# A change to a kernel

A Trainium2 kernel in Tile for eight cores. Each change is traced through the code before it is run; then its result is given, and at the end why.

## The inputs

From the reference program:

~~~python
D_MODEL = 1024
BATCH = 1
SEQ = 256
DEPTH = 2
GLA_HEADS = 4
GLA_KEY = D_MODEL // 2
GLA_VAL = D_MODEL
GLA_DK = GLA_KEY // GLA_HEADS
GLA_DV = GLA_VAL // GLA_HEADS
GLA_GATE_RANK = 16
GLA_TAU = 16.0
GLA_CHUNK = 64
GLA_SPLITS = (GLA_KEY, GLA_KEY, GLA_VAL, GLA_VAL, GLA_GATE_RANK)
GLA_COLS = 2 * GLA_KEY + 2 * GLA_VAL + GLA_GATE_RANK
RWKV_DIM = D_MODEL // 2
RWKV_HEAD = 64
RWKV_HEADS = RWKV_DIM // RWKV_HEAD
RWKV_DECAY_RANK = 64
RWKV_A_RANK = 64
RWKV_G_RANK = 128
RWKV_SPLITS = (RWKV_DIM, RWKV_DECAY_RANK, RWKV_DIM, RWKV_DIM, RWKV_A_RANK, RWKV_G_RANK)
RWKV_COLS = 3 * RWKV_DIM + RWKV_DECAY_RANK + RWKV_A_RANK + RWKV_G_RANK
RWKV_LN_EPS = 64e-5
N_IN = GLA_COLS + RWKV_COLS + 2 * D_MODEL
FFN_DIM = ((8 * D_MODEL // 3 + 255) // 256) * 256
N_EXPERTS = 8
MOE_TOP_K = 2
MOE_FFN = 7 * D_MODEL // 2
N_DENSE = (DEPTH + 1) // 2
N_MOE = DEPTH // 2
NORM_EPS = 1e-6
kernel_name = 'hybrid_gla_rwkv7_moe_adaln'
~~~

The reference program's inputs, by name, type and shape, before any split over the cores:

~~~text
x: bfloat16 [1, 256, 1024]
c: bfloat16 [1, 1024]
w_ada: bfloat16 [2, 1024, 6144]
b_ada: bfloat16 [2, 6144]
ln1_g: bfloat16 [2, 1024]
ln2_g: bfloat16 [2, 1024]
w_in: bfloat16 [2, 1024, 6928]
gla_alpha_up: bfloat16 [2, 16, 512]
gla_alpha_b: bfloat16 [2, 512]
gla_norm_g: bfloat16 [2, 1024]
gla_w_o: bfloat16 [2, 1024, 1024]
rwkv_mu: bfloat16 [2, 1792]
rwkv_w0: bfloat16 [2, 512]
rwkv_w2: bfloat16 [2, 64, 512]
rwkv_a0: bfloat16 [2, 512]
rwkv_a2: bfloat16 [2, 64, 512]
rwkv_g2: bfloat16 [2, 128, 512]
rwkv_k_k: bfloat16 [2, 512]
rwkv_k_a: bfloat16 [2, 512]
rwkv_r_k: bfloat16 [2, 8, 64]
rwkv_lnx_g: bfloat16 [2, 512]
rwkv_lnx_b: bfloat16 [2, 512]
rwkv_w_o: bfloat16 [2, 512, 1024]
w_out: bfloat16 [2, 1024, 1024]
ffn_w1: bfloat16 [1, 1024, 2816]
ffn_w3: bfloat16 [1, 1024, 2816]
ffn_w2: bfloat16 [1, 2816, 1024]
moe_router: bfloat16 [1, 1024, 8]
moe_w1: bfloat16 [1, 8, 1024, 3584]
moe_w3: bfloat16 [1, 8, 1024, 3584]
moe_w2: bfloat16 [1, 8, 3584, 1024]
lnf_g: bfloat16 [1024]
~~~

## The kernel

This version passes the check below. Parts that the changes do not touch are left out, as marked.

~~~python
import math
from concourse import mybir, bass
from concourse.masks import make_identity
from concourse.kernels.custom_comms import mesh
A = mybir.AluOpType
F = mybir.ActivationFunctionType
BF = mybir.dt.bfloat16
F32 = mybir.dt.float32
HF = mybir.dt.float16
X = mybir.AxisListType.X
G8 = [list(range(8))]
ALL = ("core_a", "core_b", "hbm")
KAP = 0.5 * math.exp(-0.5)
NM = 10
H0 = 16
# ... lines 16 to 30 left out
def kernel(tc, ins, outs):
    nc = tc.nc
    V, S, P, D, Q = nc.vector, nc.scalar, nc.gpsimd, nc.sync, nc.tensor
# ... lines 34 to 38 left out
    cst = tc.sbuf_pool(name="cst", bufs=1)
# ... lines 40 to 42 left out
    with cst as cst, wts as wts, act as act, psp as psp:
        cnt = [0]
        def ps(tag="ps"):
            cnt[0] += 1
            return psp.tile([128, 512], F32, name=f"ps{cnt[0]}", tag=tag, bufs=5 if tag == "ps" else 3)
        CLS = ((64, "s64", 16), (256, "s256", 10), (512, "s512", 18), (1024, "s1k", 16), (2048, "s2k", 5), (4096, "s4k", 5))
        GCLS = ((256, "g256", 2), (512, "g512", 12), (1024, "g1k", 14))
        def at(shape, dt, name, bufs=1, cls=CLS):
            n = math.prod(shape[1:]) * (4 if dt == F32 else 2)
            cnt[0] += 1
            for lim, tag, b in cls:
                if n <= lim:
                    return act.tile(shape, dt, name=f"{name}_{cnt[0]}", tag=tag, bufs=b)
        def gt(shape, dt, name):
            return at(shape, dt, name, cls=GCLS)
        with tc.manual_schedule(engines={mybir.EngineType.Activation, mybir.EngineType.PE}):
            ident = cst.tile([128, 128], BF, name="ident")
            make_identity(nc, ident[:])
            mhalf = cst.tile([128, 2], F32, name="mhalf")
            V.memset(mhalf[:], -0.5)
            ones_f = cst.tile([128, 64], F32, name="ones_f")
            V.memset(ones_f[:], 1.0)
            identf = cst.tile([128, 128], F32, name="identf")
            V.tensor_copy(identf[:], ident[:])
            ones_b = cst.tile([128, 128], BF, name="ones_b")
            V.memset(ones_b[:], 1.0)
            k8 = cst.tile([8, 128], BF, name="k8")
            V.memset(k8[:], 1.0 / 1024.0)
            c64 = cst.tile([64, 64], BF, name="c64")
# ... lines 72 to 103 left out
            ones8 = cst.tile([8, 128], F32, name="ones8")
            V.memset(ones8[:], 1.0 / 256.0)
            oh = cst.tile([8, 1], F32, name="oh")
            V.tensor_copy(oh[:], prb[:, bass.ds(vpid, 1)])
            V.tensor_scalar(out=sel8[:], in0=ones8[:], scalar1=oh[:, 0:1], scalar2=None, op0=A.mult)
            def after(x, y, sync=True):
                c = mybir.DependencyClass.Sync if sync else mybir.DependencyClass.NoSync
                tc.add_manual_dep(x.ins, y.ins.name, mybir.DependencyInfo(c, mybir.DependencyReason.DATA), reason="order")
            xtok = act.tile([128, 2, 128], BF, name="xtok")
            vrs = [cst.tile([128, 128], BF, name=f"vr{i}") for i in range(3)]
# ... lines 114 to 118 left out
            def vload(g, name, src, n, w=128, c0=0, new=True, eng=None):
                if new:
                    row[name] = (g, nrow[g])
                    nrow[g] += n
                r = row[name][1]
# ... lines 124 to 129 stand in the diff
            vload(0, "ln1", ins["ln1_g"][:, :], 2, eng=S)
            MU = [("rk", [(0, True, 64), (576, True, 64)]), ("vw", [(1088, True, 64), (512, False, 64)]), ("ad", [(1600, False, 64)]),
                  ("gd", [(1664, False, 128)])]
            for nm, parts in MU:
                c0 = 0
                for i, (o, dyn, w) in enumerate(parts):
                    sl = bass.ds(ppid * 64 + o, w) if dyn else slice(o, o + w)
                    vload(1, "mu" + nm, ins["rwkv_mu"][:, sl], 2, w, c0, i == 0)
# ... lines 138 to 155 stand in the diff
                    i = D.dma_start(out=dst, in_=src)
                    if issued:
                        after(i, issued[-1], False)
# ... lines 159 to 165 stand in the diff
            ada_r = {}
            def ada_q(ss):
                def mk(s_):
                    def f():
                        if wada[0] is None:
                            wada[0] = wts.tile([128, 8, 2, 128], BF, name="wada0", tag="moe", bufs=NM)
                        return wada[0][:, :, s_, :], ins["w_ada"][0].rearrange("(k p) c -> p k c", p=128)[:, :, bass.ds(spid * 128 + s_ * 1024, 128)]
                    return f
                queue.extend(mk(s_) for s_ in ss)
            def ada_block_q(l, i, base, n):
                def mk(h):
                    def f():
                        if (l, i) not in ada_r:
                            ada_r[l, i] = wts.tile([128, 8, 128 * n], BF, name=f"wadr{l}{i}", tag="moe", bufs=NM)
                        return ada_r[l, i][:, 4 * h:4 * h + 4, :], ins["w_ada"][l].rearrange("(k p) c -> p k c", p=128)[:, 4 * h:4 * h + 4, bass.ds(spid * 128 * (4 if l == 0 else 6) + base, 128 * n)]
                    return f
                queue.extend([mk(0), mk(1)])
            def small_q():
                queue.append(lambda: (vrs[2][0:6, :], ins["b_ada"][1].rearrange("(s c) -> s c", s=6)[:, bass.ds(spid * 128, 128)]))
                queue.append(lambda: (vrs[2][6:7, :], ins["lnf_g"][:].unsqueeze(0)))
# ... lines 186 to 192 left out
            WB = ("ga", "gb", "pg", "vg", "kg", "q")
# ... lines 194 to 204 left out
            LW = {"w2": ([64, 64], lambda l: ins["rwkv_w2"][l]), "a2": ([64, 64], lambda l: ins["rwkv_a2"][l]),
# ... lines 206 to 209 left out
            def lw_q(l, names):
                def mk(nm):
                    def f():
                        shp, src = LW[nm]
                        lw[l][nm] = wts.tile(shp, BF, name=f"{nm}{l}", tag=nm, bufs=2)
# ... lines 215 to 219 left out
            def ffn_q():
                def one(nm):
                    def f(h):
                        def g():
                            if nm not in fw:
                                fw[nm] = wts.tile([128, 8, 352], BF, name="f" + nm, tag="moe", bufs=NM)
# ... lines 226 to 237 left out
            def moe_src(n, fc, i):
                k0, kn = i * 8 // MSUB, 8 // MSUB
                if n == "w2":
                    src = ins["moe_w2"][0, 0][fc * 512:(fc + 1) * 512, :].rearrange("(f p) c -> p f c", p=128)
# ... lines 242 to 246 left out
            def moe_q(fc):
                def mk(n, i):
                    def f():
                        if (n, fc) not in mw:
                            mw[n, fc] = moe_tile(n, fc)
                        sl, src = moe_src(n, fc, i)
                        return mw[n, fc][:, sl, :], src
# ... lines 254 to 258 left out
            lw_q(0, ("w2", "a2", "g2", "aup"))
            win_q(0, WA[4:])
            FREE = len(queue)
            win_q(0, WB)
            ada_block_q(0, 0, 2048, 4)
            small_q()
            lw_q(0, ("wo", "rwo", "wout"))
# ... lines 266 to 271 stand in the diff
            ada_block_q(1, 1, 384, 3)
            lw_q(1, ("wo", "rwo", "wout"))
            N2 = len(queue) - FREE - N0 - N1
# ... lines 275 to 277 left out
            pump(FREE)
            tabs = []
            def columns(g):
                n = nrow[g]
                pv = ps()
                Q.matmul(pv[:, 0:n], lhsT=vrs[g][:n, :], rhs=ident[:n, :n], start=True, stop=True)
                vec = cst.tile([128, n], F32, name=f"vec{g}")
                V.tensor_copy(vec[:], pv[:, 0:n])
                hlf = cst.tile([128, n], F32, name=f"hlf{g}")
                V.tensor_scalar(out=hlf[:], in0=vec[:], scalar1=0.5, scalar2=None, op0=A.mult)
                t = {"vec": vec, "hlf": hlf}
                if g == 1:
                    t["omv"] = cst.tile([128, n], F32, name="omv")
                    V.tensor_scalar(out=t["omv"][:], in0=vec[:], scalar1=-1.0, scalar2=1.0, op0=A.mult, op1=A.add)
# ... lines 292 to 294 left out
            def vc(name, l=0, n=128, t="vec", a=0):
                g, r = row[name]
                return tabs[g][t][a:n, r + l:r + l + 1]
# ... lines 298 to 302 left out
            V.scalar_tensor_tensor(out=cact[:], in0=cth[:], scalar=1.0, in1=tabs[0]["hlf"][:, 0:8], op0=A.add, op1=A.mult)
# ... lines 304 to 310 left out
            def adaln_rest(l):
# ... lines 312 to 317 left out
                mo = cst.tile([128, nb], F32, name=f"mo{l}")
                V.tensor_copy(mo[:], pm[:, 0:nb])
                moA = cst.tile([128, 8, nb], F32, name=f"moA{l}")
                allgather(moA[:], mo[:], "R p f -> S p R f")
                g, r = row[f"bada{l}"]
                mv = moA[:].rearrange("p r s -> p (r s)").rearrange("p (s b) -> p s b", b=8)[:, :, bass.ds(vpid, 1)].rearrange("p s o -> p (s o)")
                V.tensor_tensor(out=mod[:, l, s0:6], in0=mv, in1=tabs[g]["vec"][:, r + s0:r + 6], op=A.add)
            gp = cst.tile([128, 4], F32, name="gp")
            gh = cst.tile([128, 4], F32, name="gh")
            def gains(l, i):
                s_, nm = ((1, "ln1"), (4, "ln2"))[i]
                V.scalar_tensor_tensor(out=gp[:, 2 * l + i:2 * l + i + 1], in0=mod[:, l, s_:s_ + 1], scalar=1.0, in1=vc(nm, l), op0=A.add, op1=A.mult)
# ... lines 330 to 332 left out
            for t in range(2):
                Q.matmul(pxt[:, t * 128:(t + 1) * 128], lhsT=xtok[:, t, :], rhs=ident[:], start=True, stop=True)
# ... lines 335 to 346 stand in the diff
                V.tensor_copy(ss[:], p1[0:1, 0:256])
                ss8 = at([8, 256], BF, "ss8", 2)
# ... lines 349 to 354 stand in the diff
                S.activation(out=rs[:], in_=lg[:], func=F.Exp, scale=-0.5)
                return rs
            hT = [act.tile([128, 8, 272], HF, name="hT")] * 2
            for h in hT[:1]:
                V.memset(h[:, :, H0 - 1:H0], 0.0)
            def normed(l, which, dt=BF):
# ... lines 361 to 363 left out
                P.tensor_scalar(out=xg[:], in0=xT_cur[0][:], scalar1=gp[:, i:i + 1], scalar2=None, op0=A.mult)
                xs = at([128, 256], F32, "xs", 2)
                V.tensor_tensor(out=xs[:], in0=xg[:], in1=rs[:], op=A.mult)
                hm = at([128, 256], HF, "hm", 2)
                sh = mod[:, l, 3 * which:3 * which + 1]
# ... lines 369 to 374 stand in the diff
            def chunks(t):
                return t.rearrange("p (c t) -> p c t", t=64)
            def mixer(l):
                w, d = win[l], lw[l]
                _, hm, _ = normed(l, 0)
                h = hT[0]
                allgather(h[:, :, H0:H0 + 256], hm[:], "R p f -> S p R f")
                S.preload_act_table_set(EXP_SET)
                if l == 0:
                    columns(1)
                    for i in range(2):
                        V.tensor_scalar(out=rkb[i][:], in0=ones_b[:64, :64], scalar1=vc("r_k", i, 64), scalar2=None, op0=A.mult)
                def proj(c0, M):
                    p = ps()
                    first = None
                    for k in range(8):
# ... lines 391 to 402 stand in the diff
                    return t
                def shifted(o, p, t, nm, a, b):
                    V.scalar_tensor_tensor(out=o, in0=p[a:b, 0:256], scalar=vc("mu" + nm, l, b, "vec", a), in1=t[a:b, :], op0=A.mult, op1=A.add)
                p_rk, first = proj(0, 128)
                if l == 0:
                    pump(N0 + len(WA), first)
                else:
                    pump(NMX, first)
                t = shift_tmp(p_rk, "rk", 128)
                kT = at([64, 256], F32, "kT")
                shifted(kT[:], p_rk, t, "rk", 64, 128)
                sqk = at([64, 256], BF, "sqk")
                S.activation(out=sqk[:], in_=kT[:], func=F.Square, scale=vc("k_k", l, 64))
                rT = at([64, 256], F32, "rT")
                p_vw, _ = proj(128, 128)
                t2 = shift_tmp(p_vw, "vw", 128)
                vw = at([128, 256], HF, "vw")
                shifted(vw[:], p_vw, t2, "vw", 0, 128)
                vb = vw[0:64, :]
                twd = at([64, 256], HF, "twd")
                S.activation(out=twd[:], in_=vw[64:128, :], func=F.Tanh)
                p_ad, _ = proj(384, 80)
                t3 = shift_tmp(p_ad, "ad", 64)
                pss = ps()
                for j in range(2):
                    Q.matmul(pss[:, j:j + 1], lhsT=sqk[:, ts(j)], rhs=ones_b[:64, 0:1], start=True, stop=True)
                ssm = at([128, 2], F32, "ssm")
                V.tensor_scalar(out=ssm[:], in0=pss[:, 0:2], scalar1=1e-24, scalar2=None, op0=A.max)
                inv = at([128, 2], F32, "inv")
                P.tensor_tensor(out=inv[:], in0=ssm[:], in1=mhalf[:], op=A.pow)
                dgi = at([128, 2, 128], F32, "dgi")
# ... lines 434 to 436 left out
                S.activation(out=thw[:], in_=pz[:64, 0:256], func=F.Tanh, scale=0.5, bias=vc("w0", l, 64, "hlf"))
                d1 = at([64, 256], F32, "d1")
# ... lines 439 to 464 stand in the diff
                def seg(ap):
                    return ap.rearrange("p (j c) t -> p j c t", j=2)
                def arv(a_):
# ... lines 468 to 476 stand in the diff
                P.tensor_scalar(out=kf[:], in0=tha[:], scalar1=vc("k_a", l, 64, "hlf"), scalar2=vc("k_a", l, 64, "omh"), op0=A.mult, op1=A.add)
# ... lines 478 to 487 stand in the diff
                for j in range(2):
                    Q.matmul(pA[:, 256 + j * 128:384 + j * 128], lhsT=AR[:, j, 0, :], rhs=bh[:, ts(j)], start=True, stop=True)
                Y = at([128, 2, 128], HF, "Y")
# ... lines 491 to 501 stand in the diff
                S.activation(out=tga[:], in_=p_gab[:, 0:256], func=F.Tanh, scale=0.5)
                tgb = gt([128, 256], F32, "tgb")
# ... lines 504 to 528 stand in the diff
                    V.scalar_tensor_tensor(out=sil[:], in0=thp[:], scalar=1.0, in1=p_g[:, 0:256], op0=A.add, op1=A.mult)
                    lz = gt([128, 256], F32, "lz")
                    S.activation(out=lz[:], in_=ez[:], func=F.Ln, bias=1.0)
                    la = gt([128, 256], F32, "la")
                    P.tensor_tensor(out=la[:], in0=mnz[:], in1=lz[:], op=A.subtract)
                    bc = gt([128, 256], F32, "bc")
                    V.tensor_tensor_scan(out=bc[:], data0=smask[:], data1=la[:], initial=0.0, op0=A.mult, op1=A.add)
                    G["bc"] = bc
                def g2():
                    eb = gt([128, 256], F32, "eb")
                    S.activation(out=eb[:], in_=G["bc"][:], func=F.Exp, scale=1.0 / 16.0)
                    ieb = gt([128, 256], F32, "ieb")
                    S.activation(out=ieb[:], in_=G["bc"][:], func=F.Exp, scale=-1.0 / 16.0)
                    ke = gt([128, 256], BF, "ke")
                    V.tensor_tensor(out=ke[:], in0=G["p_kq"][:, 0:256], in1=ieb[:], op=A.mult)
                    kd = gt([128, 256], BF, "kd")
                    ebl = chunks(eb[:])[:, :, 63:64].to_broadcast([128, 4, 64])
                    P.tensor_tensor(out=chunks(kd[:]), in0=chunks(ke[:]), in1=ebl, op=A.mult)
                    qe = gt([128, 256], BF, "qe")
                    V.scalar_tensor_tensor(out=qe[:], in0=G["p_kq"][:, 256:512], scalar=128 ** -0.5, in1=eb[:], op0=A.mult, op1=A.mult)
                    G.update(eb=eb, ke=ke, kd=kd, qe=qe)
                def g3():
                    pat = ps("pg")
# ... lines 552 to 555 left out
                    pvk = ps("pg")
                    for j in range(2):
                        Q.matmul(pvk[:, ts(j)], lhsT=vgT[:, ts(j)], rhs=ident[:], start=True, stop=True)
                    for j in range(2):
                        Q.matmul(pvk[:, 256 + j * 128:384 + j * 128], lhsT=G["kd"][:, ts(j)], rhs=ident[:], start=True, stop=True)
                    vk = gt([128, 4, 128], HF, "vk")
                    S.activation(out=vk[:].rearrange("p a t -> p (a t)"), in_=pvk[:], func=F.Copy)
                    G.update(att=att, vk=vk)
                def g4(n):
                    vk = G["vk"]
                    if n == 0:
                        G["pkv"] = [ps("pg"), ps("pg")]
                        for m in (0, 2, 1):
                            sl = slice(64 * (m % 2), 64 * (m % 2) + 64)
                            Q.matmul(G["pkv"][m % 2][:, m // 2 * 128:m // 2 * 128 + 128], lhsT=vk[sl, 2 + m // 2, :], rhs=vk[sl, m // 2, :], start=True, stop=True)
                    pkv = G["pkv"][n % 2][:, n // 2 * 128:n // 2 * 128 + 128]
                    gn = gt([128, 128], F32, "gS")
                    if n == 0:
                        V.tensor_copy(gn[:], pkv)
                    else:
# ... lines 576 to 582 stand in the diff
                    pO = ps("pg")
                    for j in range(2):
                        Q.matmul(pO[:, ts(j)], lhsT=G["vk"][:, j, :], rhs=G["att"][:, j, :], start=True, stop=False)
                        for hf_ in range(2):
                            n = 2 * j + hf_
                            if n:
                                Q.matmul(pO[:, n * 64:n * 64 + 64], lhsT=G[n][:], rhs=G["qe"][:, n * 64:n * 64 + 64], start=False, stop=hf_ == 1)
                    S.activation(out=sqo[:], in_=pO[:, 0:256], func=F.Square)
                    po1 = ps("pg")
                    Q.matmul(po1[0:1, 0:256], lhsT=ones_b[:, 0:1], rhs=sqo[:], start=True, stop=True)
                    sso = gt([1, 256], BF, "sso")
                    V.tensor_copy(sso[:], po1[0:1, 0:256])
                    sso8 = gt([8, 256], BF, "sso8")
                    allgather(sso8[:], sso[:], "R p f -> S (R p) f")
                    og = gt([128, 256], F32, "og")
                    V.scalar_tensor_tensor(out=og[:], in0=pO[:, 0:256], scalar=vc("gng", l, 128, "hlf"), in1=sil[:], op0=A.mult, op1=A.mult)
                    G.update(og=og, sso8=sso8)
                def g6():
                    po2 = ps("pg")
                    Q.matmul(po2[:, 0:256], lhsT=sel8[:], rhs=G["sso8"][:], start=True, stop=True)
# ... lines 603 to 617 left out
                def e1():
# ... lines 619 to 623 left out
                    for j in range(2):
                        Q.matmul(pbk[:, j * 128:j * 128 + 64], lhsT=bbar[:, ts(j)], rhs=ident[:64, :64], start=True, stop=True)
                        Q.matmul(pbk[:, j * 128 + 64:j * 128 + 128], lhsT=kbar[:, ts(j)], rhs=ident[:64, :64], start=True, stop=True)
                    BK = at([128, 2, 2, 64], HF, "BK")
                    S.activation(out=BK[:].rearrange("p j a t -> p (j a t)"), in_=pbk[:, 0:256], func=F.Copy)
                    E["BK"] = BK
                def e2():
                    pA2 = ps()
                    for j in range(2):
                        Q.matmul(pA2[:, ts(j)], lhsT=bh[:, ts(j)], rhs=AR[:, j, 1, :], start=True, stop=True)
                        Q.matmul(pA2[:, 256 + j * 128:384 + j * 128], lhsT=kh[:, ts(j)], rhs=AR[:, j, 1, :], start=True, stop=True)
                    E["RbT"] = at([128, 2, 128], HF, "RbT")
                    V.tensor_tensor(out=E["RbT"][:], in0=halves(pA2[:, 0:256]), in1=minc[:], op=A.mult)
                    E["RkT"] = at([128, 2, 128], HF, "RkT")
                    V.tensor_tensor(out=E["RkT"][:], in0=halves(pA2[:, 256:512]), in1=minc[:], op=A.mult)
                def e3():
                    rkk = at([64, 256], HF, "rkk")
                    P.tensor_tensor(out=rkk[:], in0=rT[:], in1=kp[:], op=A.mult)
                    pbn = ps()
                    Q.matmul(pbn[:64, 0:256], lhsT=rkb[l][:], rhs=rkk[:], start=True, stop=True)
                    bon = at([64, 256], F32, "bon")
                    V.tensor_tensor(out=bon[:], in0=pbn[:64, 0:256], in1=vb, op=A.mult)
# ... lines 646 to 651 stand in the diff
                        Q.matmul(pR[:, j * 128:j * 128 + 64], lhsT=AR[:, j, 0, :], rhs=ident[:64, :64], start=True, stop=True)
                        Q.matmul(pR[:, j * 128 + 64:j * 128 + 128], lhsT=AkT[:, j, :], rhs=Vc[:, j, :], start=True, stop=True)
# ... lines 654 to 663 stand in the diff
                YX = [(Y, Xm)]
                def square(i):
                    Y, Xm = YX[i]
# ... lines 667 to 669 left out
                    if i < 4:
                        for j in range(2):
                            Q.matmul(pq[:, ts(j)], lhsT=Y[:, j, :], rhs=Xm[:, j, :], start=True, stop=True)
                    Yn, Xn = at([128, 2, 128], HF, "Y"), None
                    S.activation(out=Yn[:].rearrange("p j t -> p (j t)"), in_=pq[:, 256:512], func=F.Copy)
# ... lines 675 to 678 left out
                def apply(i):
                    pr_ = ps()
                    for j in range(2):
                        Q.matmul(pr_[:, ts(j)], lhsT=YX[i][0][:, j, :], rhs=E["R"][:, ts(j)], start=True, stop=True)
                    Rn = at([128, 256], HF, "R")
# ... lines 684 to 700 stand in the diff
                apply(3)
                e3()
# ... lines 703 to 710 stand in the diff
                pQ = ps()
                for j in range(2):
                    Q.matmul(pQ[:64, ts(j)], lhsT=Rv[:, j, 0, :], rhs=RbT[:, j, :], start=True, stop=True)
                pH = [ps(), ps()]
                for n in (0, 2, 1):
                    j, o = n // 2, 64 * (n % 2)
                    sl = slice(o, o + 64)
                    pe = pH[n % 2][:64, j * 128:j * 128 + 64]
                    Q.matmul(pe, lhsT=BK[sl, j, 0, :], rhs=Rv[sl, j, 1, :], start=True, stop=False)
                    Q.matmul(pe, lhsT=BK[sl, j, 1, :], rhs=Vc[sl, j, :], start=False, stop=True)
                    if n:
                        Q.matmul(pH[n % 2][:64, j * 128 + 64:j * 128 + 128], lhsT=Rv[sl, j, 0, :], rhs=BK[sl, j, 0, :], start=True, stop=True)
                Sb = [None] * 4
                Sb[1] = at([64, 64], HF, "Sb")
                S.activation(out=Sb[1][:], in_=pH[0][:64, 0:64], func=F.Copy)
                Gm = at([64, 2, 64], HF, "Gm")
                Hs = at([64, 2, 64], F32, "Hs")
                for n in (1, 2):
# ... lines 729 to 735 stand in the diff
                    pS = ps()
                    Q.matmul(pS[:64, 0:64], lhsT=Gm[:, n - 1, :], rhs=Sb[n][:], start=True, stop=True)
                    Sb[n + 1] = at([64, 64], HF, "Sb")
                    V.tensor_tensor(out=Sb[n + 1][:], in0=pS[:64, 0:64], in1=Hs[:, n - 1, :], op=A.add)
                sqy = at([64, 256], BF, "sqy")
                pY = ps()
                for j in range(2):
                    Q.matmul(pY[:64, ts(j)], lhsT=Rv[:, j, 1, :], rhs=RbT[:, j, :], start=True, stop=False)
                    Q.matmul(pY[:64, ts(j)], lhsT=Vc[:, j, :], rhs=RkT[:, j, :], start=False, stop=False)
                    for hf_ in range(2):
# ... lines 746 to 755 stand in the diff
                S.activation(out=rsd[:], in_=lnv[:], func=F.Exp, scale=-0.5)
                y1 = at([64, 256], F32, "y1")
                V.scalar_tensor_tensor(out=y1[:], in0=pY[:64, 0:256], scalar=vc("lnx_g", l, 64), in1=rsd[:], op0=A.mult, op1=A.mult)
                y2 = at([64, 256], F32, "y2")
                V.tensor_tensor(out=y2[:], in0=y1[:], in1=E["bl"][:], op=A.add)
                ub = at([64, 256], HF, "ub")
# ... lines 762 to 773 stand in the diff
                ma = at([128, 256], F32, "ma")
                V.scalar_tensor_tensor(out=ma[:], in0=tga[:], scalar=1.0, in1=pya[:, 0:256], op0=A.add, op1=A.mult)
                pyb = ps()
                for k in range(4):
                    Q.matmul(pyb[:, 0:256], lhsT=d["rwo"][:, k, :], rhs=ubA[:, k, :], start=k == 0, stop=k == 3)
                mb = at([128, 256], F32, "mb")
                V.scalar_tensor_tensor(out=mb[:], in0=tgb[:], scalar=1.0, in1=pyb[:, 0:256], op0=A.add, op1=A.mult)
                mg = at([128, 256], HF, "mg")
# ... lines 782 to 787 stand in the diff
                xn = at([128, 256], F32, "xT", 2)
                V.scalar_tensor_tensor(out=xn[:], in0=pxo[:, 0:256], scalar=gh[:, 2 * l:2 * l + 1], in1=xT_cur[0][:], op0=A.mult, op1=A.add)
                xT_cur[0] = xn
            def ffn(l):
                _, hm, _ = normed(l, 1)
                h = hT[1]
                allgather(h[:, :, H0:H0 + 256], hm[:], "R p f -> S p R f")
                S.preload_act_table_set(EXP_SET)
                acs = []
                first = None
                for j, (m0, M) in enumerate(MT):
                    p1, p3 = ps(), ps()
                    for pp, nm in ((p1, "w1"), (p3, "w3")):
                        for k in range(8):
# ... lines 802 to 808 stand in the diff
                    V.scalar_tensor_tensor(out=u[:M], in0=th[:M], scalar=1.0, in1=p1[:M, 0:256], op0=A.add, op1=A.mult)
# ... lines 810 to 817 stand in the diff
                        Q.matmul(p[:, 0:256], lhsT=fw["w2"][:M, j, k, :], rhs=acs[j][:M, k, :], start=j == 0 and k == 0, stop=j == 2 and k == 7)
                xn = at([128, 256], F32, "xT", 2)
                V.scalar_tensor_tensor(out=xn[:], in0=p[:, 0:256], scalar=mod[:, l, 5:6], in1=xT_cur[0][:], op0=A.mult, op1=A.add)
                xT_cur[0] = xn
            W = 128
            def moe(l):
                xs, hm, sh = normed(l, 1)
                S.preload_act_table_set(EXP_SET)
                pump(len(queue), None)
                hf = at([128, 256], F32, "hf")
                V.tensor_scalar(out=hf[:], in0=xs[:], scalar1=sh, scalar2=None, op0=A.add)
                rtf = cst.tile([128, 8], F32, name="rtf")
# ... lines 830 to 836 left out
                allgather(lgA[:], lgp[:], "R p f -> S p R f")
                pt = ps()
                for t in range(2):
                    Q.matmul(pt[:, t * 128:(t + 1) * 128], lhsT=hm[:, t * 128:(t + 1) * 128], rhs=ident[:], start=True, stop=True)
# ... lines 841 to 847 stand in the diff
                for t in range(2):
                    V.max(out=mx[:, t, :], in_=lg[:, t * 8:(t + 1) * 8])
                le = at([128, 2], F32, "le")
# ... lines 851 to 861 left out
                V.tensor_scalar(out=den[:], in0=ee[:, 0, :], scalar1=1.0, scalar2=None, op0=A.add)
# ... lines 863 to 882 left out
                def experts(st, weights):
                    s0 = st * W
                    heT = at([128, 8, W], HF, "heT")
                    for q4 in range(2):
                        pg = ps()
# ... lines 888 to 924 left out
                    for q2 in range(4):
# ... lines 926 to 929 left out
                        dst = part[:, 2 * q2:2 * q2 + 2, :].rearrange("p m s -> p (m s)")
# ... lines 931 to 941 left out
                for r in range(8):
                    Q.matmul(px[:, 0:256], lhsT=ident[:], rhs=got[:, r, :], start=r == 0, stop=r == 7)
                xn = at([128, 256], F32, "xT", 2)
                V.scalar_tensor_tensor(out=xn[:], in0=px[:, 0:256], scalar=mod[:, l, 5:6], in1=xT_cur[0][:], op0=A.mult, op1=A.add)
# ... lines 946 to 959 left out
            V.scalar_tensor_tensor(out=yf[:], in0=xT_cur[0][:], scalar=vc("lnf", 0), in1=rs[:], op0=A.mult, op1=A.mult)
            pf = ps()
            for t in range(2):
# ... lines 963 to 969 stand in the diff
~~~

## The check

Each version is built for the chip and then run in the instruction-level simulator with its race detector on. The run must end, and the outputs must be finite and agree with the reference within bounds. A version can fail by a data race, a semaphore race, a deadlock, NaN or inf, wrong values, a read of memory that it has not written, or a refusal by the build. The simulator fills memory that was never written with NaN and refuses most reads of bytes that still belong to an earlier tile. Tile gives a tile its slot at its first write; tiles of one tag take their slots in the order in which the code first writes them, while other ready work may be reordered; a deadlock over slots is found when the kernel is built.

## Change 1, to the kernel above

~~~diff
--- before.py
+++ after.py
@@ -124,6 +124,7 @@
                 (eng or P).dma_start(out=vrs[g][r:r + n, c0:c0 + w], in_=src)
             def bada(g, l, q, eng):
                 vload(g, f"bada{l}", ins["b_ada"][l].rearrange("(s c) -> s c", s=6)[:, bass.ds(q * 128, 128)], 6, eng=eng)
+            S.preload_act_table_set("exp_and_others")
             vload(0, "c", ins["c"][0].rearrange("(k p) -> k p", p=128), 8, eng=D)
             D.dma_start(out=xtok[:], in_=ins["x"][0].rearrange("(t p) d -> p t d", p=128))
             bada(0, 0, apid, S)
@@ -138,18 +139,19 @@
                     c0 += w
             for nm in ("k_k", "w0", "a0"):
                 vload(1, nm, ins["rwkv_" + nm][:, :], 2, 64)
-            for nm in ("k_a", "lnx_g", "lnx_b"):
-                vload(1, nm, ins["rwkv_" + nm][:, :], 2, 64, eng=S)
-            vload(1, "r_k", ins["rwkv_r_k"][:, 0, :], 2, 64, eng=S)
-            vload(1, "alb", ins["gla_alpha_b"][:, :], 2, eng=S)
-            vload(1, "gng", ins["gla_norm_g"][:, :], 2, eng=S)
-            vload(1, "ln2", ins["ln2_g"][:, :], 2, eng=S)
+            def late_loads():
+                for nm in ("k_a", "lnx_g", "lnx_b"):
+                    vload(1, nm, ins["rwkv_" + nm][:, :], 2, 64, eng=S)
+                vload(1, "r_k", ins["rwkv_r_k"][:, 0, :], 2, 64, eng=S)
+                vload(1, "alb", ins["gla_alpha_b"][:, :], 2, eng=S)
+                vload(1, "gng", ins["gla_norm_g"][:, :], 2, eng=S)
+                vload(1, "ln2", ins["ln2_g"][:, :], 2, eng=S)
             row["bada1"], row["lnf"] = (2, 0), (2, 6)
             nrow[2] = 7
             rtb = cst.tile([128, 8], BF, name="rtb")
             queue = []
             issued = []
-            DEPTH = 3
+            DEPTH = 4
             def pump(n, gate=None):
                 for _ in range(min(n, len(queue))):
                     dst, src = queue.pop(0)()
@@ -159,7 +161,7 @@
                     if gate is not None:
                         after(i, gate)
                         gate = None
-                    if len(issued) >= DEPTH and len(issued) >= FREE:
+                    if len(issued) >= DEPTH:
                         after(i, issued[-DEPTH])
                     issued.append(i)
             wada = [None, None]
@@ -266,6 +268,7 @@
             ffn_q()
             N0 = len(queue) - FREE
             win_q(1, WA + WB)
+            NWB = 4
             N1 = len(queue) - FREE - N0
             lw_q(1, ("w2", "a2", "g2", "aup"))
             ada_block_q(1, 0, 0, 3)
@@ -335,12 +338,17 @@
             xT = at([128, 256], F32, "xT", 2)
             V.tensor_copy(xT[:], pxt[:, 0:256])
             LN_SET, EXP_SET = "natural_log_exp_and_others", "exp_and_others"
-            def allgather(dst, src, pat, sizes=None):
-                mesh.tile_mesh_allgather_device(tc, dst, src, pat, sizes, replica_groups=G8)
+            def allgather(dst, src, pat, sizes=None, stream=None):
+                mesh.tile_mesh_allgather_device(tc, dst, src, pat, sizes, replica_groups=G8, stream=stream)
+            first_norm = [0]
+            NW = 14
             def rstd(xT, nm):
                 sq = at([128, 256], BF, "sq", 2)
                 S.activation(out=sq[:], in_=xT[:], func=F.Square)
                 S.preload_act_table_set(LN_SET)
+                if first_norm:
+                    first_norm.pop()
+                    late_loads()
                 p1 = ps()
                 Q.matmul(p1[0:1, 0:256], lhsT=ones_b[:, 0:1], rhs=sq[:], start=True, stop=True)
                 ss = at([1, 256], BF, "ss", 2)
@@ -349,6 +357,7 @@
                 allgather(ss8[:], ss[:], "R p f -> S (R p) f")
                 p2 = ps()
                 Q.matmul(p2[:, 0:256], lhsT=k8[:], rhs=ss8[:], start=True, stop=True)
+                warm(NW)
                 lg = at([128, 256], F32, "lnms", 2)
                 S.activation(out=lg[:], in_=p2[:, 0:256], func=F.Ln, bias=eps6[:, 0:1])
                 rs = at([128, 256], F32, "rs", 2)
@@ -369,6 +378,12 @@
                 V.tensor_scalar(out=hm[:], in0=xs[:], scalar1=sh, scalar2=None, op0=A.add)
                 return xs, hm, sh
             xT_cur = [xT]
+            wz = cst.tile([128, 256], BF, name="wz")
+            V.memset(wz[:], 0.0)
+            def warm(n):
+                p = ps()
+                for _ in range(n):
+                    Q.matmul(p[:, 0:256], lhsT=ident[:], rhs=wz[:], start=True, stop=True)
             ts = lambda j: slice(j * 128, (j + 1) * 128)
             def halves(t):
                 return t.rearrange("p (j t) -> p j t", j=2)
@@ -391,12 +406,10 @@
                         i = Q.matmul(p[:M, 0:257], lhsT=w[:, k, c0:c0 + M], rhs=h[:, k, H0 - 1:H0 + 256], start=k == 0, stop=k == 7)
                         first = first or i
                     return p, first
-                def gproj(*cs):
-                    p = ps("pg")
-                    for a_, c0 in enumerate(cs):
-                        for k in range(8):
-                            i = Q.matmul(p[:, a_ * 256:a_ * 256 + 256], lhsT=w[:, k, c0:c0 + 128], rhs=h[:, k, H0:H0 + 256], start=k == 0, stop=k == 7)
-                    return p, i
+                def gproj(p, a_, c0):
+                    for k in range(8):
+                        i = Q.matmul(p[:, a_ * 256:a_ * 256 + 256], lhsT=w[:, k, c0:c0 + 128], rhs=h[:, k, H0:H0 + 256], start=k == 0, stop=k == 7)
+                    return i
                 def shift_tmp(p, nm, M):
                     t = at([128, 256], F32, "shtmp")
                     S.activation(out=t[:M], in_=p[:M, 1:257], func=F.Identity, scale=vc("mu" + nm, l, M, "omv"))
@@ -439,26 +452,27 @@
                 V.tensor_scalar(out=d1[:], in0=thw[:], scalar1=1.0, scalar2=None, op0=A.add)
                 cl = at([64, 256], F32, "cl")
                 V.tensor_tensor_scan(out=cl[:], data0=smask[:64, :], data1=d1[:], initial=0.0, op0=A.mult, op1=A.add)
+                adb = at([64, 256], HF, "adb")
+                shifted(adb[:], p_ad, t3, "ad", 0, 64)
+                pza = ps()
+                Q.matmul(pza[:64, 0:256], lhsT=d["a2"][:], rhs=adb[:], start=True, stop=True)
+                tha = at([64, 256], F32, "tha")
+                S.activation(out=tha[:], in_=pza[:64, 0:256], func=F.Tanh, scale=0.5, bias=vc("a0", l, 64, "hlf"))
+                pab = gt([16, 256], HF, "pab")
+                S.activation(out=pab[:], in_=p_ad[64:80, 1:257], func=F.Copy)
                 LamX = at([64, 4, 65], F32, "LamX")
                 V.memset(LamX[:, :, 0:1], 1.0)
                 Lam, Lamp = LamX[:, :, 1:65], LamX[:, :, 0:64]
                 S.activation(out=Lam, in_=chunks(cl[:]), func=F.Exp, scale=-KAP)
                 iLam = at([64, 256], F32, "iLam")
                 S.activation(out=iLam[:], in_=cl[:], func=F.Exp, scale=KAP)
-                for j in range(2):
-                    V.tensor_scalar(out=dgi[:, j, :], in0=identf[:], scalar1=inv[:, j:j + 1], scalar2=None, op0=A.mult)
-                adb = at([64, 256], HF, "adb")
-                shifted(adb[:], p_ad, t3, "ad", 0, 64)
-                pab = gt([16, 256], HF, "pab")
-                S.activation(out=pab[:], in_=p_ad[64:80, 1:257], func=F.Copy)
+                V.tensor_tensor(out=dgi[:], in0=identf[:].unsqueeze(1).to_broadcast([128, 2, 128]),
+                                in1=inv[:].unsqueeze(2).to_broadcast([128, 2, 128]), op=A.mult)
                 p_gd, _ = proj(256, 128)
                 pin = ps()
                 for j in range(2):
                     Q.matmul(pin[:64, ts(j)], lhsT=ones_f[:], rhs=dgi[:, j, :], start=True, stop=True)
-                pza = ps()
-                Q.matmul(pza[:64, 0:256], lhsT=d["a2"][:], rhs=adb[:], start=True, stop=True)
-                tha = at([64, 256], F32, "tha")
-                S.activation(out=tha[:], in_=pza[:64, 0:256], func=F.Tanh, scale=0.5, bias=vc("a0", l, 64, "hlf"))
+                t4 = shift_tmp(p_gd, "gd", 128)
                 kkn = at([64, 256], F32, "kkn")
                 V.scalar_tensor_tensor(out=kkn[:], in0=kT[:], scalar=vc("k_k", l, 64), in1=pin[:64, 0:256], op0=A.mult, op1=A.mult)
                 AR = at([64, 2, 2, 128], BF, "AR")
@@ -468,9 +482,9 @@
                     return AR[:, :, a_, :].rearrange("p j (c t) -> p j c t", c=2)
                 V.scalar_tensor_tensor(out=arv(0), in0=seg(chunks(kkn[:])), scalar=-1.0, in1=seg(Lamp), op0=A.mult, op1=A.mult)
                 av = at([64, 256], F32, "av")
-                V.tensor_scalar(out=av[:], in0=tha[:], scalar1=0.5, scalar2=0.5, op0=A.mult, op1=A.add)
+                P.tensor_scalar(out=av[:], in0=tha[:], scalar1=0.5, scalar2=0.5, op0=A.mult, op1=A.add)
                 ai = at([64, 256], F32, "ai")
-                V.tensor_tensor(out=ai[:], in0=av[:], in1=iLam[:], op=A.mult)
+                P.tensor_tensor(out=ai[:], in0=av[:], in1=iLam[:], op=A.mult)
                 bh = at([64, 256], BF, "bh")
                 V.tensor_tensor(out=bh[:], in0=kkn[:], in1=ai[:], op=A.mult)
                 kf = at([64, 256], F32, "kf")
@@ -478,10 +492,13 @@
                 kp = at([64, 256], F32, "kp")
                 P.tensor_tensor(out=kp[:], in0=kT[:], in1=kf[:], op=A.mult)
                 kh = at([64, 256], BF, "kh")
-                t4 = shift_tmp(p_gd, "gd", 128)
                 pz2 = ps("pg")
                 Q.matmul(pz2[:, 0:256], lhsT=d["aup"][:], rhs=pab[:], start=True, stop=True)
-                p_gab, _ = gproj(1024, 1152)
+                p_gab = ps("pg")
+                gproj(p_gab, 0, 1024)
+                azb = gt([128, 256], F32, "azb")
+                S.activation(out=azb[:], in_=pz2[:, 0:256], func=F.Abs, bias=vc("alb", l))
+                gproj(p_gab, 1, 1152)
                 pA = ps()
                 for j in range(2):
                     Q.matmul(pA[:, j * 128:(j + 1) * 128], lhsT=bh[:, ts(j)], rhs=AR[:, j, 0, :], start=True, stop=True)
@@ -491,11 +508,9 @@
                 V.tensor_tensor(out=Y[:], in0=halves(pA[:, 0:256]), in1=mstr[:], op=A.mult)
                 Xm = at([128, 2, 128], HF, "Xm")
                 V.tensor_tensor(out=Xm[:], in0=halves(pA[:, 256:512]), in1=mlow[:], op=A.mult)
-                V.scalar_tensor_tensor(out=kh[:], in0=kp[:], scalar=1.0 / 64.0, in1=iLam[:], op0=A.mult, op1=A.mult)
                 gdT = at([128, 256], F32, "gdT")
                 shifted(gdT[:], p_gd, t4, "gd", 0, 128)
-                azb = gt([128, 256], F32, "azb")
-                S.activation(out=azb[:], in_=pz2[:, 0:256], func=F.Abs, bias=vc("alb", l))
+                V.scalar_tensor_tensor(out=kh[:], in0=kp[:], scalar=1.0 / 64.0, in1=iLam[:], op0=A.mult, op1=A.mult)
                 mnz = gt([128, 256], F32, "mnz")
                 V.tensor_scalar(out=mnz[:], in0=pz2[:, 0:256], scalar1=vc("alb", l), scalar2=0.0, op0=A.add, op1=A.min)
                 tga = gt([128, 256], F32, "tga")
@@ -504,25 +519,18 @@
                 S.activation(out=tgb[:], in_=p_gab[:, 256:512], func=F.Tanh, scale=0.5)
                 ez = gt([128, 256], F32, "ez")
                 S.activation(out=ez[:], in_=azb[:], func=F.Exp, scale=-1.0)
+                p_g = ps("pg")
+                gproj(p_g, 0, 896)
                 thg = at([128, 256], F32, "thg")
-                S.activation(out=thg[:], in_=gdT[:], func=F.Tanh, scale=0.5)
-                p_g, _ = gproj(896, 768)
+                thp = gt([128, 256], F32, "thp")
+                vgT = gt([128, 256], HF, "vgT")
+                sil = gt([128, 256], F32, "sil")
+                sg = at([128, 256], HF, "sg")
                 pvc = ps()
                 for j in range(2):
                     Q.matmul(pvc[:, j * 64:(j + 1) * 64], lhsT=vb[:, ts(j)], rhs=cen[:], start=True, stop=True)
                 Vc = at([128, 2, 64], HF, "Vc")
                 V.tensor_copy(Vc[:], halves(pvc[:, 0:128]))
-                thp = gt([128, 256], F32, "thp")
-                S.activation(out=thp[:], in_=p_g[:, 0:256], func=F.Tanh, scale=0.5)
-                S.preload_act_table_set(LN_SET)
-                vgT = gt([128, 256], HF, "vgT")
-                S.activation(out=vgT[:], in_=p_g[:, 256:512], func=F.Copy)
-                sil = gt([128, 256], F32, "sil")
-                sg = at([128, 256], HF, "sg")
-                P.tensor_scalar(out=sg[:], in0=thg[:], scalar1=0.5, scalar2=0.5, op0=A.mult, op1=A.add)
-                pK = ps()
-                for j in range(2):
-                    Q.matmul(pK[:, ts(j)], lhsT=kh[:, ts(j)], rhs=AR[:, j, 0, :], start=True, stop=True)
                 AkT = at([128, 2, 128], HF, "AkT")
                 G = {}
                 def g1():
@@ -576,7 +584,7 @@
                         V.scalar_tensor_tensor(out=gn[:], in0=G["gS"][:], scalar=G["eb"][:, n * 64 + 63:n * 64 + 64], in1=pkv, op0=A.mult, op1=A.add)
                     G["gS"] = gn
                     gb = gt([128, 128], BF, f"gSb{n}")
-                    P.tensor_copy(gb[:], gn[:])
+                    S.activation(out=gb[:], in_=gn[:], func=F.Copy)
                     G[n + 1] = gb
                 def g5():
                     sqo = gt([128, 256], BF, "sqo")
@@ -646,6 +654,9 @@
                     E["bl"] = at([64, 256], F32, "bl")
                     P.tensor_scalar(out=E["bl"][:], in0=bon[:], scalar1=vc("lnx_b", l, 64), scalar2=None, op0=A.add)
                 def e0():
+                    pK = ps()
+                    for j in range(2):
+                        Q.matmul(pK[:, ts(j)], lhsT=kh[:, ts(j)], rhs=AR[:, j, 0, :], start=True, stop=True)
                     V.tensor_tensor(out=AkT[:], in0=halves(pK[:, 0:256]), in1=mstr[:], op=A.mult)
                     pR = ps()
                     for j in range(2):
@@ -654,10 +665,15 @@
                     R = at([128, 256], HF, "R")
                     S.activation(out=R[:], in_=pR[:, 0:256], func=F.Copy)
                     E["R"] = R
-                def e4():
-                    G["p_kq"], last = gproj(640, 512)
+                def e6():
+                    S.activation(out=thg[:], in_=gdT[:], func=F.Tanh, scale=0.5)
+                    S.activation(out=thp[:], in_=p_g[:, 0:256], func=F.Tanh, scale=0.5)
+                    S.preload_act_table_set(LN_SET)
+                    P.tensor_scalar(out=sg[:], in0=thg[:], scalar1=0.5, scalar2=0.5, op0=A.mult, op1=A.add)
+                def e7():
+                    S.activation(out=vgT[:], in_=p_g[:, 256:512], func=F.Copy)
                     if l == 0:
-                        pump(len(WB))
+                        pump(NWB)
                 def e5():
                     shifted(rT[:], p_rk, t, "rk", 0, 64)
                     V.tensor_tensor(out=arv(1), in0=seg(chunks(rT[:])), in1=seg(Lam), op=A.mult)
@@ -684,17 +700,22 @@
                     V.tensor_tensor(out=Rn[:], in0=pr_[:, 0:256], in1=E["R"][:], op=A.add)
                     E["R"] = Rn
                 square(0)
+                p_kq = G["p_kq"] = ps("pg")
+                gproj(p_kq, 0, 640)
+                e6()
                 e0()
-                e4()
                 square(1)
                 apply(0)
+                gproj(p_kq, 1, 512)
                 e5()
                 g1()
                 square(2)
                 apply(1)
+                gproj(p_g, 1, 768)
                 e2()
                 square(3)
                 apply(2)
+                e7()
                 e1()
                 g2()
                 square(4)
@@ -703,8 +724,6 @@
                 apply(4)
                 g3()
                 apply(5)
-                for n in range(3):
-                    g4(n)
                 R = E["R"]
                 Rv = R[:].rearrange("p (j a t) -> p j a t", j=2, a=2)
                 BK, RbT, RkT = E["BK"], E["RbT"], E["RkT"]
@@ -729,7 +748,9 @@
                     o = 128 * (n // 2)
                     V.scalar_tensor_tensor(out=Gm[:, n - 1, :], in0=identf[:64, :64], scalar=Lam[:, n, 63:64],
                                            in1=pH[n % 2][:64, o + 64:o + 128], op0=A.mult, op1=A.add)
-                    V.tensor_copy(Hs[:, n - 1, :], pH[n % 2][:64, o:o + 64])
+                    S.activation(out=Hs[:, n - 1, :], in_=pH[n % 2][:64, o:o + 64], func=F.Copy)
+                for n in range(3):
+                    g4(n)
                 Qm = at([64, 2, 128], HF, "Qm")
                 V.tensor_tensor(out=Qm[:], in0=halves(pQ[:64, 0:256]), in1=AR[:, :, 1, :], op=A.add)
                 for n in range(1, 3):
@@ -746,10 +767,10 @@
                         n = 2 * j + hf_
                         if n:
                             Q.matmul(pY[:64, n * 64:n * 64 + 64], lhsT=Sb[n][:], rhs=Qm[:, j, hf_ * 64:hf_ * 64 + 64], start=False, stop=hf_ == 1)
-                g5()
                 S.activation(out=sqy[:], in_=pY[:64, 0:256], func=F.Square)
                 pvr = ps()
                 Q.matmul(pvr[:64, 0:256], lhsT=c64[:], rhs=sqy[:], start=True, stop=True)
+                g5()
                 lnv = at([64, 256], F32, "lnv")
                 S.activation(out=lnv[:], in_=pvr[:64, 0:256], func=F.Ln, bias=epsl[:64, 0:1])
                 rsd = at([64, 256], F32, "rsd")
@@ -762,12 +783,13 @@
                 V.tensor_tensor(out=ub[:], in0=y2[:], in1=E["gT"][:], op=A.mult)
                 g6()
                 ubA = at([128, 4, 256], HF, "ubA")
-                allgather(ubA[:], ub[:], "R (q k) t -> S (R q) k t", {"q": 16})
+                allgather(ubA[:], ub[:], "R (q k) t -> S (R q) k t", {"q": 16}, "b")
                 uaA = G["uaA"]
                 if l == 0:
                     adaln_rest(0)
                     gate_half(0)
                     gains(0, 1)
+                warm(10)
                 pya = ps()
                 for k in range(8):
                     Q.matmul(pya[:, 0:256], lhsT=d["wo"][:, k, :], rhs=uaA[:, k, :], start=k == 0, stop=k == 7)
@@ -782,6 +804,7 @@
                 V.tensor_tensor(out=mg[:], in0=ma[:], in1=mb[:], op=A.add)
                 mgA = at([128, 8, 256], HF, "mgA")
                 allgather(mgA[:], mg[:], "R (q k) t -> S (R q) k t", {"q": 16})
+                warm(10)
                 pxo = ps()
                 for k in range(8):
                     Q.matmul(pxo[:, 0:256], lhsT=d["wout"][:, k, :], rhs=mgA[:, k, :], start=k == 0, stop=k == 7)
@@ -802,7 +825,7 @@
                             i = Q.matmul(pp[:M, 0:256], lhsT=fw[nm][:, k, m0:m0 + M], rhs=h[:, k, H0:H0 + 256], start=k == 0, stop=k == 7)
                             first = first or i
                     if j == 0:
-                        pump(N2, first)
+                        pump(N2 + len(WB) - NWB, first)
                     th = at([128, 256], F32, "fth", 2)
                     S.activation(out=th[:M], in_=p1[:M, 0:256], func=F.Tanh, scale=0.5)
                     u = at([128, 256], F32, "fu", 2)
@@ -810,8 +833,9 @@
                     a = at([128, 256], HF, "fa", 3)
                     V.scalar_tensor_tensor(out=a[:M], in0=p3[:M, 0:256], scalar=0.5, in1=u[:M], op0=A.mult, op1=A.mult)
                     aA = at([128, 8, 256], HF, f"faA{j}")
-                    allgather(aA[:M], a[:M], "R p f -> S p R f")
+                    allgather(aA[:M], a[:M], "R p f -> S p R f", None, "b" if j == 1 else None)
                     acs.append(aA)
+                warm(8)
                 p = ps()
                 for j, (m0, M) in enumerate(MT):
                     for k in range(8):
@@ -841,7 +865,7 @@
                 hk = at([128, 2, 128], HF, "hk")
                 S.activation(out=hk[:].rearrange("p t d -> p (t d)"), in_=pt[:, 0:256], func=F.Copy)
                 hkA = at([128, 8, 256], HF, "hkA")
-                allgather(hkA[:], hk[:].rearrange("p t d -> p (t d)"), "R p f -> S p R f")
+                allgather(hkA[:], hk[:].rearrange("p t d -> p (t d)"), "R p f -> S p R f", None, "b")
                 lg = at([128, 16], F32, "lg")
                 V.tensor_reduce(out=lg[:], in_=lgA[:].rearrange("p r e -> p e r"), axis=X, op=A.add)
                 mx = at([128, 2, 8], F32, "mx")
@@ -963,7 +987,7 @@
                 Q.matmul(pf[:, t * 128:(t + 1) * 128], lhsT=yf[:, t * 128:(t + 1) * 128], rhs=ident[:], start=True, stop=True)
             yk = at([128, 256], BF, "yk")
             V.tensor_copy(yk[:], pf[:, 0:256])
-            ykA = at([128, 8, 256], BF, "ykA")
-            allgather(ykA[:], yk[:], "R p f -> S p R f")
+            ykA = at([128, 2, 8, 128], BF, "ykA")
+            allgather(ykA[:], halves(yk[:]), "R p t d -> S p t R d")
             for t in range(2):
-                (D if t == 0 else S).dma_start(out=out[0, t * 128:(t + 1) * 128, :].rearrange("p (r d) -> p r d", r=8), in_=ykA[:, :, t * 128:(t + 1) * 128])
+                (D if t == 0 else S).dma_start(out=out[0, t * 128:(t + 1) * 128, :], in_=ykA[:, t, :, :].rearrange("p r d -> p (r d)"))
~~~

### Trace

1. Hunks in order.
 - An early `S.preload_act_table_set("exp_and_others")`.
 - Seven kinds of row load move into `late_loads()`; DEPTH goes from 3 to 4.
 - `pump` throttles from the start, without the FREE test.
 - `NWB = 4` is added.
 - `allgather` gains `stream`; `rstd` calls `late_loads` once, then `warm(NW)`.
 - `wz` (128 x 256 BF, 512 bytes) and `warm` are new; `warm` takes one `ps` bank.
 - `gproj` fills one half of a given `pg` bank.
 - `tha`, `pab`, `pza` and `t4` move; `dgi` becomes one broadcast multiply; `av` and `ai` go to Pool.
 - `azb`, `kh`, `thg`, `thp`, `vgT`, `sg` and `pK` move; `e4` is replaced by `e6`, `e7` and inline `gproj` calls.
 - `gb` in `g4` moves from Pool to ScalarE (tag `g256`); `Hs` moves from VectorE to ScalarE.
 - The `g4` loop moves after `Hs`; `g5` moves after the `pvr` matmul.
 - Some gathers take stream "b"; `warm` calls are added; the ffn pump count changes; `ykA` changes layout.

2. Row loads. Are the late rows present before use? `vload` sets `row[name]` and `nrow[1]` when called, which is inside the first `rstd`, reached through `normed(0, 0)`. `columns(1)` runs later in the same mixer and covers all rows. `gains(0, 1)`, which needs `ln2`, is later still. The order of names in group 1 is as before, so row numbers hold.

3. Queue counts. Pumped from layer 0 on: N0 + len(WA), then 4, then N2 + 6 - 4. With one entry per window name the sum is N0 + N1 + N2, as before. The last two WB windows arrive in `ffn`, ahead of mixer 1. `len(issued) >= 4` makes `issued[-4]` exist. The edges point backwards in issue order, so the chain has no cycle of its own.

4. `warm` name and data. `rstd` refers to `warm` before its definition in the text, but it is called from `normed` inside `mixer`, after `def warm`. `wz` is memset to 0.0 and `ident` is written, so no NaN is read. Every matmul has start=True into one bank that no engine reads.

5. Split `gproj` banks. Does the second half of `p_g` damage the first? The Trainium skill's PSUM page states that a `first_mm` matmul clears the bits of the bank but not the data; half 0 is finished by then. `thp` and `sil` read half 0 before `gproj(p_g, 1, 768)` in the code, and Tile orders same-bank accesses of two engines. `pg` slots: pz2, p_gab, p_g, then p_kq takes the slot of pz2, whose readers `azb` and `mnz` stand earlier. `pat` takes the slot of p_gab, and `pvk` that of p_g after `vgT` in `e7`. `pkv` takes those of p_kq and pat, read by `ke`, `qe` and the `att` step. No cycle appears in this tag.

6. Operands on new engines. `av` and `ai` on Pool read `tha`, `av` and `iLam`, all SBUF. `Hs` on ScalarE reads PSUM, which is legal. `gb` on ScalarE reads `gn` in SBUF, legal too. `dgi` broadcasts to [128, 2, 128] on both inputs, and element (p, j, t) is identf[p, t] * inv[p, j], the old value.

7. Slots of `gb`. `gb = gt([128, 128], BF, f"gSb{n}")` has 128 * 2 = 256 bytes, and `GCLS` starts with `(256, "g256", 2)`, so `n <= lim` selects tag `g256` with two slots. The name differs per n, but the tag is shared. `gn` is 512 bytes and goes to `g512`. The loop `for n in range(3): g4(n)` makes three `gb` tiles: G[1], G[2], G[3].
 - Trip n=0: gb takes slot 0.
 - Trip n=1: gb takes slot 1.
 - Trip n=2: gb needs slot 0 back, so G[1] must have had its last reader.

8. Who reads G[1]? In the printed code only `g5`: `Q.matmul(pO[:, n * 64:n * 64 + 64], lhsT=G[n][:], ...)` with n = 2*j + hf_ = 1. The third `gb` therefore waits for a PE matmul inside `g5`. Was that wait harmless earlier? The copy sat on Pool, which is not among `manual_schedule(engines={Activation, PE})`, so while Pool's copy waited, ScalarE and PE could go on to the `g5` matmul for n=1. G[3] is needed only by the later matmul n=3. That route was open.

9. The new route, in the written order of the two manually scheduled engines.
 - ScalarE: `Sb[1]`, `Hs` twice, gb(0), gb(1), gb(2), then `S.activation(out=sqy[:], in_=pY[:64, 0:256], func=F.Square)`.
 - PE: pQ, pH, pkv, two pS matmuls, the pY matmuls, then `Q.matmul(pvr[:64, 0:256], lhsT=c64[:], rhs=sqy[:], ...)`, then `g5`.
 Can PE reach `g5`? The pS and pY matmuls need Gm, Hs, Sb and Qm; these come from VectorE or from ScalarE work ahead of gb, so PE advances to `pvr`. `pvr` reads `sqy`. `sqy` is queued on ScalarE behind gb(2). gb(2) waits for the slot of G[1], freed by the n=1 matmul of `g5`. That matmul stands on PE behind `pvr`.

10. Is there any line that breaks the circle? Reordering could help only if ScalarE ran `sqy` before gb(2) or PE ran `g5` before `pvr`. Both engines are under manual scheduling, so their code order is kept; the Trainium skill's engine page also gives ScalarE a strict FIFO, and PE starts matmuls in program order. Could G[1] be released earlier? Its release depends on all its accessors, and `g5` is one. Could another tile alter the slot count? `sso` (1 x 256 BF) and `pab` are 512 bytes, so `g256` keeps its two slots for these tiles. The cycle exists already in layer 0, with empty slots at the start.

11. Remaining places. `ykA` as [128, 2, 8, 128] with "S p t R d" gives for each t a row of 8 * 128 columns in rank order, matching the former output, and is still 4096 bytes. The `stream` argument belongs to a library whose lines are not printed; it is not judged. The `warm(10)` banks wait only for earlier `ps` readers and add nothing to the circle.

12. Weighing. The only fault followed to the end is the cycle gb(2) on ScalarE, `g5` matmul n=1 on PE, `pvr` on PE, `sqy` on ScalarE, gb(2). It holds on every schedule that keeps the manual order, and a slot deadlock is found when the kernel is built, ahead of any value or race. The forecast is a deadlock, from moving the `gb` copy to ScalarE together with placing `g5` behind `pvr`.

Verdict before the run: it deadlocks (chance of passing: 4 in 100).

### Result

The version deadlocked.

~~~text
concourse.bass_interp.DeadlockException: Deadlock detected!
Tile gSb2_142_738 (needed by I-739, InstActivation from kernel.py::587) is waiting for a slot of tag 'g256' of pool 'act' (bufs=2); all of that tag's slots are held by gSb0_138_730, gSb1_140_734.
If the tiles on a line above must be live at the same time, raise bufs= for their tag or give some of them another tag.
Core 0, ins I-759, InstActivation from kernel.py::770 deadlocked waiting for instruction I-739, InstActivation from kernel.py::587 to start in instruction I-759
Core 0, ins I-761, InstMatmult from kernel.py::772 deadlocked waiting for instruction I-759, InstActivation from kernel.py::770 to complete in instruction I-761
Core 0, ins I-764, InstMatmult from kernel.py::593 deadlocked waiting for instruction I-761, InstMatmult from kernel.py::772 to start in instruction I-764
Core 0, ins I-765, InstMatmult from kernel.py::597 deadlocked waiting for instruction I-764, InstMatmult from kernel.py::593 to start in instruction I-765
Core 0, ins I-766, InstMatmult from kernel.py::593 deadlocked waiting for instruction I-765, InstMatmult from kernel.py::597 to start in instruction I-766
Core 0, ins I-766, InstMatmult from kernel.py::593 deadlocked waiting for instruction I-764, InstMatmult from kernel.py::593 to start in instruction I-766
Core 0, ins I-767, InstMatmult from kernel.py::597 deadlocked waiting for instruction I-766, InstMatmult from kernel.py::593 to start in instruction I-767
Core 0, ins I-767, InstMatmult from kernel.py::597 deadlocked waiting for instruction I-765, InstMatmult from kernel.py::597 to start in instruction I-767
Core 0, ins I-768, InstMatmult from kernel.py::597 deadlocked waiting for instruction I-739, InstActivation from concourse/ker
~~~

## Trying a fix

Steps 7 to 10 found it. gSb2 (I-739) wants a g256 slot held by gSb0 and gSb1; sqy (I-759) waits behind it, pvr (I-761) needs sqy, and the g5 matmuls (I-764 to I-767), which free G[1], stand behind pvr. The third gb must follow sqy and G[1]'s reader.

~~~diff
--- before.py
+++ after.py
@@ -596,4 +596,6 @@
                             if n:
                                 Q.matmul(pO[:, n * 64:n * 64 + 64], lhsT=G[n][:], rhs=G["qe"][:, n * 64:n * 64 + 64], start=False, stop=hf_ == 1)
+                        if j == 0:
+                            g4(2)
                     S.activation(out=sqo[:], in_=pO[:, 0:256], func=F.Square)
                     po1 = ps("pg")
@@ -750,5 +752,5 @@
                                            in1=pH[n % 2][:64, o + 64:o + 128], op0=A.mult, op1=A.add)
                     S.activation(out=Hs[:, n - 1, :], in_=pH[n % 2][:64, o:o + 64], func=F.Copy)
-                for n in range(3):
+                for n in range(2):
                     g4(n)
                 Qm = at([64, 2, 128], HF, "Qm")
~~~

ScalarE now runs sqy before the third gb, whose slot is freed by the n=1 matmul already written ahead of it; G[3] is ready before n=3. PE keeps its order, no space is added, and both engine moves stay. gn for n=2 still reads pkv before po1 needs a pg slot. The remaining risk is a second fault hidden so far: the stream argument, the changed pump counts or the late row loads. Chance of passing: 72 in 100.

The patched version passed the check.

The run confirms that the deadlock is gone and that nothing behind it fails; the patched version was not run on a chip. The patch cures the fault. It gives up having the third state copy issued beside the first two. The cause is wrong in two places. Of I-764 to I-767, "which free G[1]", only I-765 reads `G[1]`. "The third gb must follow" is no necessity: a third `g256` slot would also open this circle, as the message hints with `bufs=`; that was not run, and it takes 256 bytes more per partition.

## Why change 1 failed

The deciding rule, that a tile waits at its first write for a free slot of its tag and that `manual_schedule` keeps ScalarE and PE in written order, comes from the check's description, the message and the code. Before the change the copy sat on Pool, outside the manual set, and `g5()` stood before the Square. With the `g4` loop after `Hs`, where the change puts it, either one alone would keep the circle open. With the loop in its old place, ahead of `Sb[1]`, the copy on ScalarE would close a like circle even with `g5()` before the Square: the first `pS` matmul stands on PE before `g5` and needs `Sb[1]`, which would stand on ScalarE behind the third `gb`.

On a chip. The build stops while the instructions are being ordered, so no program exists and nothing reaches a chip.

The trace in hindsight. The forecast was right, and steps 7 to 10 decided it. Step 10 says "`g256` keeps its two slots for these tiles" without seeing the left-out lines, where other users of the tag could stand; the byte counts are right, and the message names just two `gb` holders, so the step holds.

Steps 3 and 5 leaned on left-out lines (queue entries, the `att` block). The repair leaves the `stream` gathers, the `warm` banks, the late loads and the pump counts as they were, and the patched version passed, which settles those doubts for the simulator.

To carry over. When a copy into a rotating tag moves onto an engine under manual scheduling, or its consumer moves later, count the tiles live together against `bufs`, and check whether the reader that frees the oldest slot stands, directly or through another engine, behind the write that waits for it.
